# A change to a kernel

A Trainium2 kernel in raw Bass. Each change is traced through the code before it is run; then its result is given, and at the end why.

## The inputs

From the reference program:

~~~python
D_MODEL = 2048
BATCH = 1
SEQ = 256
DEPTH = 1
D_HGRN = D_MODEL // 2
HGRN_HEAD_DIM = 128
HGRN_HEADS = D_HGRN // HGRN_HEAD_DIM
D_CONV = D_MODEL - D_HGRN
D_MIX = D_HGRN + D_CONV
CONV_WIDTH = 3
CHUNK = 64
D_FF = -(-8 * D_MODEL // (3 * 256)) * 256
EPS = 1e-6
SPLIT_SIZES = (D_HGRN, D_HGRN, D_HGRN, D_HGRN, D_HGRN, D_CONV, D_CONV, D_CONV)
D_IN_PROJ = sum(SPLIT_SIZES)
SPLIT_OFFSETS = [int(o) for o in np.cumsum(SPLIT_SIZES)[:-1]]
N_HEADS_MLA = 8
Q_LORA_RANK = 512
KV_LORA_RANK = 512
QK_NOPE_DIM = 128
QK_ROPE_DIM = 64
QK_HEAD_DIM = QK_NOPE_DIM + QK_ROPE_DIM
V_HEAD_DIM = 128
MLA_WIDTH = N_HEADS_MLA * V_HEAD_DIM
N_HEADS_SB = 8
SB_HEAD_DIM = 128
SB_WIDTH = N_HEADS_SB * SB_HEAD_DIM
D_FF_2 = -(-8 * D_MODEL // (3 * 256)) * 256
D_IN = Q_LORA_RANK + KV_LORA_RANK + QK_ROPE_DIM + 3 * SB_WIDTH + 2 * D_MODEL
Q_BLOCK = 128
ROPE_THETA = 10000.0
_drawn_inputs = setup_inputs
def setup_inputs(seed=0):
    out = dict(first_inputs(seed))
    for name, value in second_inputs(seed + 1).items():
        if name != "x":
            out[name + "_2"] = value
    return out
def setup_inputs(seed=0):
    import zlib
    import numpy as np
    out = dict(_drawn_inputs(seed))
    spreads = {}
    factors = {'hgrn_norm_w': 6.934,
     'ffn_norm_w': 4.356,
     'final_norm_w': 2.677,
     'g_norm1_2': 7.138,
     'g_norm2_2': 4.209,
     'g_q_latent_2': 8.0,
     'g_kv_latent_2': 8.0,
     'g_q_head_2': 8.0,
     'g_k_head_2': 8.0}
    for name, (base, spread) in spreads.items():
        noise = np.random.default_rng([zlib.crc32(name.encode()), seed]).standard_normal(out[name].shape)
        drawn = base * np.exp(spread * noise) if base else spread * noise
        out[name] = __import__('jax').numpy.asarray(drawn.astype(out[name].dtype))
    for name, factor in factors.items():
        out[name] = (out[name] * factor).astype(out[name].dtype)
    return out
~~~

## The kernel

This version passes the check below. Parts that the changes do not touch are left out, as marked.

~~~python
from contextlib import ExitStack
from dataclasses import dataclass
import numpy as np
import concourse.bass as bass
from concourse import mybir
P = 128
S = 256
D = 2048
KT = D // P
EPS = 1e-6
BIG = -1.0e30
ALU = mybir.AluOpType
# ... lines 13 to 25 left out
KB = 1024
# ... lines 27 to 34 left out
    VEC_AT[_name] = NVEC
    NVEC += _w
# ... lines 37 to 43 stand in the diff
    name: str
    nb: int
    groups: tuple
    lhs: str
    kts: tuple = ()
    index: int = 0
def plan_blocks():
    blocks = []
    def add(kind, arg, name, nb, groups, lhs, kts=None):
# ... lines 53 to 61 left out
    at = {"q": 0, "ff": 2, "fb": 4, "i": 6, "gate": 8, "b": 10, "c": 12, "h": 14}
    for g in range(2):
        for kind in ("q", "ff", "fb", "i", "gate", "c", "h", "b"):
# ... lines 65 to 80 left out
    for i, key in enumerate(("qs", "ks")):
# ... lines 82 to 94 left out
        self.blocks = plan_blocks()
        self.at = {(b.kind,) + b.arg: b for b in self.blocks}
# ... lines 97 to 171 left out
        self.first, self.last, self.vis, self.split_at = {}, {}, {}, {d: -1 for d in range(AHEAD)}
# ... lines 173 to 185 left out
        self.buf, self.after, ring = {}, {}, []
# ... lines 187 to 233 left out
    def ev(self, name, *key):
        self.n[name] = self.n.get(name, 0) + 1
        if not self.real:
            assert (name,) + key not in self.value, (name, key)
            self.value[(name,) + key] = self.n[name]
        return self.of(name), 1
    def on(self, name, *key):
        if not self.real:
            return self.of(name), 1
        return self.of(name), self.value[(name,) + key]
    def again(self):
        self.real, self.n, self.banks = True, {}, 0
def two_block_kernel(nc, a, out):
    ctx = ExitStack()
    with ctx:
        def sem(name):
            return ctx.enter_context(nc.semaphore(name))
        pl = Plan({n: v.shape[0] for n, v in a.items()})
        bk = Counts(sem)
        ev, on = bk.ev, bk.on
# ... lines 254 to 256 left out
        def at(name, shape, dt, offset):
            assert offset + nbytes(shape) <= nc.sbuf_usable_end, (name, offset)
            return nc.alloc_sbuf_tensor_at(name, shape, dt, offset=offset)
# ... lines 260 to 270 left out
        hH = new("hH", [P, KT, S], F32R)
        hL = new("hL", [P, KT, S], F32R)
# ... lines 273 to 284 left out
        T2 = [new(f"two{i}", [P, 2, 512]) for i in range(2)]
        T = [t[:, m, :] for t in T2 for m in range(2)] + [new(f"tmp{i}", [P, 512]) for i in range(4, 7)]
        ada_at = take(4 * KB)
        AD = [at(f"adacc{i}", [P, 512], F32, ada_at + 2 * KB * i) for i in range(2)]
        arena = top[0]
        mix_at = top[0]
# ... lines 291 to 296 stand in the diff
        TA = new("TA", [P, 2048])
        TB = new("TB", [P, 1024])
# ... lines 299 to 304 left out
        U = new("U", [P, 4, S + 2])
# ... lines 306 to 308 left out
        aH = new("aH", [P, 24, S], F32R)
        aL_at = top[0]
        aL = new("aL", [P, 24, S], F32R)
        for i, kt in enumerate((20, 0, 4, 8)[:SPARE]):
# ... lines 313 to 319 left out
        FT = new("turned", [P, 2, 512])
# ... lines 321 to 334 left out
        qs = new("qs", [P, 8, S])
        ks = new("ks", [P, 8, S])
# ... lines 337 to 341 left out
        gl = [at(f"gl{i}", [P, 2, 512], F32, o) for i, o in enumerate(gl_at)]
# ... lines 343 to 352 left out
        def acc(b, m):
            return banks[2 * (b.index % 2) + m]
        def summed(b, m):
            return acc(b, m)[:, :].rearrange("p (a b) -> p b a", b=2)
        def plain(t):
            return t.rearrange("p (b a) -> p b a", b=2)
        def acc_free(b, m):
            return sem_acc[2 * (b.index % 2) + m], 1
        def acc_read(b, m):
            return sem_acc[2 * (b.index % 2) + m], pl.acc_n[b.index, m] + 1
        def next_bank(e, *key):
            n = bk.banks
            bk.banks += 1
            bk.bank[key] = n
            if n >= 4:
                e.wait_ge(sem_side[n % 4], n // 4)
            return banks[4 + n % 4]
        def side(*key):
            return banks[4 + bk.bank.get(key, 0) % 4]
        def side_free(*key):
            return sem_side[bk.bank.get(key, 0) % 4], 1
        def side_read(*key):
            n = bk.bank.get(key, 0) if not bk.real else bk.bank[key]
            return sem_side[n % 4], n // 4 + 1
# ... lines 377 to 387 left out
        def vc(name, i=0, n=1):
            return vec[:, VEC_AT[name] + i:VEC_AT[name] + i + n]
# ... lines 390 to 409 left out
        def f(ap):
            return ap.bitcast(F32)
        def v4(t):
# ... lines 413 to 422 stand in the diff
            ap = t[:, :, :]
            return bass.AP(tensor=ap.tensor, offset=ap.offset + base,
                           ap=[list(ap.ap[0]), [2 * h, n // (2 * h)], [1024 + h, 2], [1, h]])
        def narrow(t, side_by_side, lo):
# ... lines 427 to 432 left out
        def ffn_tmp(j, m):
            return T[2 * (j % 2) + m]
# ... lines 435 to 444 left out
        blocks = pl.blocks
        def live(s):
            for b in blocks:
                t = s - pl.last[b.index, 1] - 1
                if 0 <= t < LIFE:
# ... lines 450 to 459 stand in the diff
        EVT = ("q", "h", "b")
# ... lines 461 to 464 left out
        def tensor_program(e):
            def turn(o, i, n=P):
                return e.transpose(o, i, ident[0:n, 0:n])
            def turn_tokens(b, m, key):
# ... lines 469 to 471 left out
                ins.then_inc(*ev("pe_turn", *key))
            def turn_pair(src, k0, key):
                o = next_bank(e, *key)
                for i in range(2):
                    for m in range(2):
                        ins = turn(o[:, P * (2 * i + m):P * (2 * i + m) + P], src(m)[:, P * (k0 + i):P * (k0 + i) + P])
                ins.then_inc(*ev("pe_turn", *key))
# ... lines 479 to 484 stand in the diff
                    for m in range(2):
                        e.wait_ge(*acc_read(b, m))
                        turn_tokens(b, m, (b.index, m))
                elif kind in ("ff", "fb") and t in (2, 3):
                    e.wait_ge(*acc_read(b, t - 2))
                    turn_tokens(b, t - 2, (b.index, t - 2))
# ... lines 491 to 504 stand in the diff
                        turn_pair(lambda m: ev_tmp(b, m)[:, :], 2 * p2, (b.index, p2))
                elif kind == "kpe" and t == 1:
                    e.wait_ge(*acc_read(b, 0))
                    o = next_bank(e, b.index)
                    for m in range(2):
                        ins = turn(o[:, P * m:P * m + P], ev_tmp(b, 0)[:, P * m:P * m + P])
                    ins.then_inc(*ev("pe_turn", b.index))
# ... lines 512 to 579 left out
            def mla_head(h, t):
                if t == 0:
                    if h == 0:
                        e.wait_ge(*side_read("rope", "k", 1))
                        e.wait_ge(*side_read("rope", "q", 1))
                    o = next_bank(e, "mla", h, "score")
                    for lo, hi, qa, ke in ((0, 128, 0, 128), (128, 384, 128, 256)):
                        e.matmul(o[:, lo:hi], qn[:, h, qa:qa + P], kn[:, h, 0:ke], start=True, stop=False)
                        ins = e.matmul(o[:, lo:hi], qr[:, h, qa:qa + P], kr[:, h // 2, 0:ke], start=False, stop=True)
                    ins.then_inc(*ev("pe_head", "mla", h, "score"))
                else:
# ... lines 591 to 598 stand in the diff
                        *ev("pe_head", "sb", h, "score"))
                else:
                    values(h, vs, "sb", t, on("dve_head", "sb", h, "p"))
# ... lines 602 to 669 left out
            def left_here(b, i, ci, m):
# ... lines 671 to 674 left out
                elif b.kind == "out" and b.arg == (0,) and i == 0 and m == 0:
                    if kt < 8:
                        e.wait_ge(*side_read("hturn", kt // 4, kt % 4 // 2))
# ... lines 678 to 688 stand in the diff
                    if (kt, m) == (0, 1):
                        e.wait_ge(*on("dve_norm", w, "one", "lo"))
                    elif kt < 8:
                        e.wait_ge(*on("dve_norm", w, m, kt // 2, "lo"))
                    elif m == 0:
                        e.wait_ge(*on("dve_norm", w, kt // 4, kt % 4 // 2, "lo"))
                elif (b.kind == "uqr" or b.kind == "nope" and b.arg == ("k", 0)) and i == 0 and m == 0:
                    e.wait_ge(*side_read(pl.at["latent", 0 if b.kind == "uqr" else 1].index, ci))
                elif b.kind == "mla" and b.arg == (0,) and i == 0 and m == 0:
                    e.wait_ge(*on("dve_ya", ci))
# ... lines 699 to 706 stand in the diff
                c, ms, _ = pl.visits[v]
                b, ci, u, hf = pl.chunks[c]
# ... lines 709 to 746 left out
        def scalar_program(e):
# ... lines 748 to 779 left out
            def block_side(b, t):
                kind, end = b.kind, pl.last[b.index, 1]
                t -= late0(b)
                if t == 0 and kind in ("q", "ff", "fb", "i", "gate", "c", "b"):
# ... lines 784 to 786 left out
                    for m in range(2):
                        o, r = summed(b, m), sc(b_r1 + m)
                        if kind == "q":
                            e.activation(plain(ev_tmp(b, m)[:, :]), o, ACT.Sigmoid, bias=0.0, scale=r).then_inc(
                                *ev("act_sig", b.index, m))
                        elif kind == "gate":
                            e.activation(plain(Gg[:, m, :]), o, ACT.Sigmoid, bias=0.0, scale=r).then_inc(
                                *ev("act_sig", b.index, m))
                        elif kind == "i":
# ... lines 796 to 801 stand in the diff
                        d = tok_half(qT[:, :], m) if kind == "q" else U[:, :, 1 + P * m:1 + P * m + P]
                        e.copy(d, v4(side(b.index, m))).then_inc(*side_free(b.index, m))
                elif kind in ("ff", "fb") and t in (2, 3):
                    m, z = t - 2, int(kind == "ff")
                    bv = v4(side(b.index, m))
                    e.wait_ge(*on("pe_turn", b.index, m))
                    e.activation(tok_half(TA[:, 1024 * z:1024 * z + 1024], m), bv, ACT.Sigmoid, bias=0.0, scale=1.0)
                    e.activation(tok_half(Kx[:, 1 - z, :], m), bv, ACT.Sigmoid, bias=0.0, scale=-1.0).then_inc(
                        *side_free(b.index, m))
                elif kind == "b" and t == 3:
                    g = b.arg[0]
                    for m in range(2):
                        e.wait_ge(*side_read(b.index, m))
                        e.copy(mH[:, 8 + 4 * g:12 + 4 * g, P * m:P * m + P], v4(T[5 + m])).then_inc(
                            *ev("act_half", b.index, m))
                elif kind == "out" and t == 1:
                    j = b.arg[0]
                    for m in range(2):
# ... lines 820 to 826 stand in the diff
                    e.wait_ge(*visit(end))
                    if b.arg == (1, 0):
                        e.wait_ge(*on("pool_pow", "r2"))
# ... lines 830 to 857 stand in the diff
                        o = acc(b, m)[:, :]
                        e.wait_ge(*on("dve_fin", j, m, "s"))
                        e.activation(o, T[5 + m][:, :], ACT.Square, bias=0.0, scale=1.0, accum_out=sc(b_ss + 8 * m + j)).then_inc(
# ... lines 861 to 863 left out
                        e.activation(o, x[:, m, 512 * j:512 * j + 512], ACT.Square, bias=0.0, scale=1.0,
                                     accum_out=sc(b_ss + 8 * m + 4 + j)).then_inc(*acc_free(b, m))
# ... lines 866 to 909 left out
                elif kind == "nope" and t == 1:
                    for m in range(2):
                        if b.arg[1] == 1:
                            e.wait_ge(*on("dve_nope", pl.at["nope", b.arg[0], 0].index, "sum", m))
                        e.wait_ge(*acc_read(b, m))
                        e.activation(NS[m][:, :], ev_tmp(b, m)[:, :], ACT.Square, bias=0.0, scale=1.0).then_inc(
                            *ev("act_sq", b.index, m))
                elif kind == "nope" and t == 6:
                    which, n = b.arg
                    d = qn if which == "q" else kn
                    for m in range(2):
                        e.wait_ge(*on("pe_turn", b.index, m))
                        e.activation(d[:, 4 * n:4 * n + 4, P * m:P * m + P], v4(side(b.index, m)), ACT.Copy, bias=0.0,
                                     scale=vc("g_q_nope" if which == "q" else "g_k_nope")).then_inc(
# ... lines 924 to 929 stand in the diff
                    d, n = (qs if b.arg[0] == "qs" else ks), b.arg[1]
                    for m in range(2):
                        e.wait_ge(*on("pe_turn", b.index, m))
                        e.copy(d[:, 4 * n:4 * n + 4, P * m:P * m + P], v4(side(b.index, m))).then_inc(
                            *side_free(b.index, m))
# ... lines 935 to 940 stand in the diff
                        e.wait_ge(*on("pe_head", "sb", 7, "y"))
                    for m in range(2):
                        e.activation(plain(gl[i][:, m, :]), summed(b, m), ACT.Sigmoid, bias=0.0, scale=1.0).then_inc(
                            *acc_free(b, m))
                elif kind == "sb" and t in (2, 3):
                    m, j = t - 2, b.arg[0]
                    e.wait_ge(*on("pe_turn", b.index, m))
                    e.copy(hH[:, 4 * j:4 * j + 4, P * m:P * m + P], v4(side(b.index, m))).then_inc(
# ... lines 949 to 1001 left out
            def side_work(s):
# ... lines 1003 to 1007 left out
                if 5 <= s < 9:
                    for i in (2 * s - 10, 2 * s - 9):
                        e.activation(SQ[i][:, :], xT[:, 2 * i:2 * i + 2, :].rearrange("p a b -> p (a b)"), ACT.Square,
                                     bias=0.0, scale=1.0).then_inc(*ev("act_x0", i))
# ... lines 1012 to 1016 left out
                if s == ROPE0 + 4:
                    e.wait_ge(*on("dve_rope", "angle"))
                    for i in range(4):
                        ins = e.activation((sind, cosd)[i // 2][:, i % 2, 32:64], T[5][:, 32 * i:32 * i + 32], ACT.Sin,
                                           bias=0.0, scale=1.0)
# ... lines 1022 to 1060 left out
            def boundary(w, k):
# ... lines 1062 to 1105 left out
                elif k == 12:
                    for p in range(4):
                        e.wait_ge(*on("dve_norm", w, 0, p, "lo"))
                        if p == 0:
                            e.wait_ge(*on("pe_norm", w, 1, 0))
                            e.activation(AUX[0][:, 0:P], side("norm", w, 1, 0)[:, 0:P], ACT.Identity,
                                         bias=adaF[:, sh:sh + 1], scale=sc(b_A)).then_inc(*ev("act_norm", w, "one"))
# ... lines 1113 to 1137 left out
        def vector_program(e):
# ... lines 1139 to 1196 left out
            def squares_of_x(s):
# ... lines 1198 to 1218 left out
                elif s == 11:
                    e.wait_ge(*on("pe_x0"))
                    e.tensor_copy(sc(b_r1, 2), side("x0")[:, 0:2]).then_inc(*side_free("x0"))
                    e.wait_ge(*side_read("x0"))
                    mean(("r1",), b_r1, 2, D)
# ... lines 1224 to 1239 stand in the diff
                        if g == 0 and z and hd == 0:
                            e.wait_ge(*on("dve_small", "om"))
# ... lines 1242 to 1244 left out
                elif kind == "h" and t == 0:
                    c = pl.at["c", b.arg[0]]
                    e.wait_ge(*visit(end))
                    for m in range(2):
# ... lines 1249 to 1258 stand in the diff
                        for i in kts:
                            o, tap = T[5 + m][:, P * i:P * i + P], vc("conv_w", 8 * d + 4 * g + i)
                            u = U[:, i, P * m + d:P * m + d + P]
                            if d == 0:
                                ins = e.tensor_scalar(o, u, tap, None, ALU.mult)
                            else:
# ... lines 1265 to 1278 stand in the diff
                        sl = slice(P * m, P * m + P)
                        e.wait_ge(*on("act_half", b.index, m))
                        e.tensor_tensor(mL[:, kt, sl], v4(T[5 + m]), f(mH[:, kt, sl]), ALU.subtract).then_inc(
                            *ev("dve_conv", g, "lo", m))
                elif kind == "out" and t == 0:
# ... lines 1284 to 1287 left out
                    for m in range(2):
                        d = x[:, m, 512 * j:512 * j + 512]
                        e.tensor_tensor(plain(d), plain(d), summed(b, m), ALU.add).then_inc(*ev("dve_x1", b.index, m))
                elif kind == "out" and t == 2 and b.arg == (3,):
                    for m in range(2):
                        e.wait_ge(*acc_read(b, m))
                    e.tensor_reduce(sc(b_r2, 2), sc(ssq, 8).rearrange("p (a b) -> p a b", a=2), AX_X,
# ... lines 1295 to 1301 stand in the diff
                    if b.arg == (1, 0):
                        e.wait_ge(*on("pool_pow", "r2"))
                        e.tensor_tensor(sc(b_rr, 2), sc(b_r2, 2), sc(b_r2, 2), ALU.mult).then_inc(*ev("dve_small", "rr"))
                        e.wait_ge(*on("dve_small", "rr"))
                    for m in range(2):
                        d, o = plain(ffn_tmp(j, m)[:, :]), summed(b, m)
                        e.wait_ge(*on("act_sig", b.index, m))
                        if f_ == 1:
                            e.scalar_tensor_tensor(d, o, sc(b_rr + m), d, ALU.mult, ALU.mult).then_inc(*acc_free(b, m))
                        else:
                            e.tensor_tensor(d, o, d, ALU.mult).then_inc(*acc_free(b, m))
                elif kind == "fup" and t == 0:
                    f_, j = b.arg
# ... lines 1315 to 1351 stand in the diff
                    for m in range(2):
                        d = x[:, m, 512 * j:512 * j + 512]
                        e.tensor_tensor(plain(d), plain(d), summed(b, m), ALU.add).then_inc(*acc_free(b, m))
# ... lines 1355 to 1432 left out
                elif kind == "mla" and t == 0:
                    j = b.arg[0]
                    e.wait_ge(*visit(end))
                    for m in range(2):
                        if m == 0:
                            e.wait_ge(*acc_read(pl.at["gl", j], 1))
                        e.tensor_tensor(plain(ffn_tmp(j, m)[:, :]), summed(b, m), plain(gl[j][:, m, :]), ALU.mult).then_inc(
                            *acc_free(b, m))
                elif kind == "sb" and t == 0:
                    j = b.arg[0]
                    e.wait_ge(*visit(end))
                    e.wait_ge(*acc_read(pl.at["gl", j + 4], 1))
                    for m in range(2):
                        g = gl[4 + j][:, m, :]
                        e.tensor_tensor(plain(g), summed(b, m), plain(g), ALU.mult).then_inc(*acc_free(b, m))
                    for m in range(2):
# ... lines 1449 to 1455 stand in the diff
                    e.tensor_tensor(hL[:, kt, sl], v4(side(b.index, m)), f(hH[:, kt, sl]), ALU.subtract).then_inc(
                        *side_free(b.index, m))
                elif kind == "out2" and b.arg[0] < 3 and t == 0:
                    e.wait_ge(*visit(end))
                    if b.arg[0] == 0:
# ... lines 1461 to 1466 stand in the diff
                e.tensor_tensor(plain(s), plain(d), summed(b, m), ALU.add).then_inc(*ev("dve_fin", j, m, "s"))
                e.wait_ge(*on("dve_fin", j, m, "s"))
                e.tensor_tensor(d, s, fwB[:, sl], ALU.mult).then_inc(*ev("dve_fin", j, m, "x"))
            def gated_add(b, part, j, m):
                sl = slice(512 * j, 512 * j + 512)
# ... lines 1472 to 1532 left out
            def hgrn(g, u):
                lev = hlev(u) if u >= 6 else None
                if u == 0:
                    e.wait_ge(*on("dve_gates", g, 0, 5))
                    e.tensor_tensor(KC[:, :], Kx[:, 0, :], Kx[:, 1, :], ALU.add).then_inc(*ev("dve_hgrn", g, "kc"))
# ... lines 1538 to 1546 stand in the diff
                    e.wait_ge(*on("act_kc", g, lev))
                    if lev:
                        e.wait_ge(*on("dve_hgrn", g, lev - 1, "t"))
                    carry(g, lev, Kx, 0, 0, 1, "u3")
                    carry(g, lev, Kx, 1, 1, 0, "u4")
# ... lines 1552 to 1648 left out
                    e.scalar_tensor_tensor(s[:, 0:384], side("mla", h, "score")[:, 0:384], float(192.0 ** -0.5),
                                           amask[:, 0, :], ALU.mult, ALU.add).then_inc(*side_free("mla", h, "score"))
# ... lines 1651 to 1666 left out
                    e.scalar_tensor_tensor(s[:, 0:384], side("sb", h, "score")[:, 0:384], float(128.0 ** -0.5),
                                           amask[:, 1, :], ALU.mult, ALU.add).then_inc(*side_free("sb", h, "score"))
# ... lines 1669 to 1683 left out
                    e.tensor_tensor(ybL[:, h, :], side("sb", h, "y")[:, 0:S], f(ybH[:, h, :]), ALU.subtract).then_inc(
                        *side_free("sb", h, "y"))
            def boundary(w, k):
# ... lines 1687 to 1716 left out
                def halved(key, aux, k0, tl, n):
                    z = aux[:, 0:2 * n].rearrange("p (a b) -> p a b", a=2)
                    hi, lo = hH[:, k0:k0 + 2, tl], hL[:, k0:k0 + 2, tl]
# ... lines 1720 to 1723 left out
                def piece(m, p):
                    halved((m, p), AUX[p], 2 * p, slice(P * m, P * m + P), P)
# ... lines 1726 to 1748 left out
                elif k == 12:
                    hi, lo = hH[:, 0, P:S], hL[:, 0, P:S]
# ... lines 1751 to 1754 left out
                    hi, lo = hH[:, 1, P:S], hL[:, 1, P:S]
# ... lines 1756 to 1963 left out
def layout(inputs):
# ... lines 1965 to 1989 left out
    half = np.arange(32, dtype=np.float32)
# ... lines 1991 to 2017 left out
~~~

## The check

Each version is built for the chip and then run in the instruction-level simulator with its race detector on. The run must end, and the outputs must be finite and agree with the reference within bounds. A version can fail by a data race, a semaphore race, a deadlock, NaN or inf, wrong values, a read of memory that it has not written, or a refusal by the build. The simulator fills memory that was never written with NaN and refuses most reads of bytes that still belong to an earlier tile. The race detector takes semaphore waits and drains, with what follows from them, as order. Queue order serves between TensorE's matmuls and transposes, except in the row-tile case below; on another engine it does not order a compute instruction's write after an earlier compute instruction's read, whatever the distance. It also counts as data races, when nothing orders them, two engines on one PSUM bank and 32-partition quadrant, reads included; two matmuls from different row tiles of one tiling mode into one bank and quadrant; and two Pool instructions in which different Q7 cores both read or both write the same 16 partitions, the cores being counted from each operand's start partition. A wait on an engine's compute instruction covers its earlier compute instructions. Most reads of SBUF or PSUM bytes last written under another tensor's name are refused, padding included.

## Change 1, to the kernel above

~~~diff
--- before.py
+++ after.py
@@ -37,7 +37,7 @@
 PARTS = ((0, 6), (6, 11))
 ADA_BATCHES = (range(8), range(8, 16), range(16, 20), range(20, 24))
 XT_AT = (0, 2, 4, 6, 8, 10, 12, 16)
-@dataclass
+@dataclass(eq=False)
 class Block:
     kind: str
     arg: tuple
@@ -291,6 +291,8 @@
         mH = new("mH", [P, KT, S], F32R)
         mL = new("mL", [P, KT, S], F32R)
         xT = at("xT", [P, KT, S], F32, mix_at)
+        way = {k0: at(f"way{k0}", [P, 2, 512], F32, mix_at + 16 * KB + k0 * KB) for k0 in (8, 12)}
+        bT = at("bT", [P, 4, S], F32, mix_at + 8 * KB)
         Qx = at("Qx", [P, 2, 1024], F32, x_at)
         Kx = at("Kx", [P, 2, 1024], F32, x_at + 8 * KB)
         qT = new("qT", [P, 1024])
@@ -413,10 +415,10 @@
             return t[:, :].rearrange("p (a b) -> p a b", a=4)
         def v8(t):
             return t[:, :].rearrange("p (a b) -> p a b", a=8)
-        def by_token(ap):
-            return ap.rearrange("p k (i t) -> p i k t", t=32)
-        def in_turn(m):
-            return FT[:, m, :].rearrange("p (i k t) -> p i k t", i=4, k=4)
+        def flat(t):
+            return t.rearrange("p a b -> p (a b)")
+        def as_features(t):
+            return flat(t).rearrange("p (k s) -> p k s", k=4)
         def tok_half(t3, m):
             return t3.rearrange("p (a b) -> p a b", a=4)[:, :, P * m:P * m + P]
         def pair_ap(t, base, n, h):
@@ -450,10 +452,60 @@
                     yield b, t
         def late0(b):
             return 5 if b.index == 0 else 0
-        ups = [b for b in blocks if b.kind == "fup" and b.arg[1] + 1 not in (PARTS[0][1], PARTS[1][1])]
-        MOVES = tuple((q, i) for q in range(4) for i in range(4))
-        def moved(b, q, i):
-            return FT[32 * q:32 * q + 32, :, P * i:P * i + P], T2[b.arg[1] % 2][32 * i:32 * i + 32, :, P * q:P * q + P]
+        FAR = (("fup", None), ("sb", 3), ("out", 3), ("heads", None), ("q", None), ("ff", None), ("h", 1), ("b", 1))
+        def is_far(b):
+            return any(b.kind == kind and (n is None or b.arg[0] < n) for kind, n in FAR)
+        def last_up(b):
+            return b.kind == "fup" and b.arg[1] + 1 in (PARTS[0][1], PARTS[1][1])
+        def pace(b):
+            return (3, 1) if last_up(b) else (2, 1) if b.kind == "heads" else (3, 0)
+        def settled(b):
+            return 2 + -(-16 // sum(pace(b)))
+        def rows_at(b):
+            if b.kind in ("fup", "sb"):
+                return T2[b.arg[-1] % 2][:, :, :]
+            if b.kind == "out":
+                return x[:, :, 512 * b.arg[0]:512 * b.arg[0] + 512]
+            return T2[b.index % 2][:, :, :]
+        def between(b):
+            if b.kind in ("fup", "sb", "out"):
+                return FT[:, :, :]
+            if b.kind == "heads":
+                return gl[0][:, :, :] if b.arg == ("ks", 1) else T2[1 - b.index % 2][:, :, :]
+            k0 = 8 if (b.kind, b.arg[0]) == ("ff", 0) else 12
+            return way[k0][:, :, :]
+        def features_at(b):
+            n = b.arg[-1]
+            if b.kind in ("fup", "sb", "out"):
+                return as_features(T2[n % 2][:, :, :])
+            if b.kind == "heads":
+                return (qs if b.arg[0] == "qs" else ks)[:, 4 * n:4 * n + 4, :]
+            if b.kind == "q":
+                return qT[:, :].rearrange("p (k s) -> p k s", k=4)
+            if b.kind == "ff":
+                return Kx[:, 0, :].rearrange("p (k s) -> p k s", k=4)
+            if b.kind == "h":
+                return U[:, :, 1:S + 1]
+            return bT[:, :, :]
+        def pieces(b, t, who):
+            na, nd = pace(b)
+            first = (na + nd) * (t - 2) + (0 if who == "act" else na)
+            return [divmod(k, 4) for k in range(first, min(first + (na if who == "act" else nd), 16))]
+        def piece(b, q, i):
+            d = features_at(b)[32 * q:32 * q + 32, :, :].rearrange("p k (m i c) -> p m i k c", m=2, i=4)
+            r = between(b)[32 * i:32 * i + 32, :, :].rearrange("p m (k q c) -> p m q k c", k=4, q=4)
+            return d[:, :, i, :, :], r[:, :, q, :, :]
+        def halves_of(b):
+            k0 = 4 * (b.arg[0] if b.kind == "sb" else b.arg[1] - PARTS[b.arg[1] >= 6][0])
+            return [w[:, k0:k0 + 4, :] for w in ((hH, hL) if b.kind == "sb" else (aH, aL))]
+        def last_piece(b, t, who):
+            return pieces(b, t, who) and not any(pieces(b, t_, who) for t_ in range(t + 1, settled(b)))
+        far = [b for b in blocks if is_far(b)]
+        users = {b: prev for prev, b in zip(far, far[1:]) if (b.kind, b.arg) != ("ff", (0,))}
+        def await_moves(e, b):
+            e.wait_ge(*on("act_moved", b.index))
+            if pace(b)[1]:
+                e.wait_ge(*on("dve_moved", b.index))
         def hlev(u):
             lev = (u - 3) // 3 - 1
             return lev if u % 3 == 0 and -1 <= lev <= 6 else None
@@ -479,6 +531,8 @@
             def block_side(b, t):
                 kind = b.kind
                 t -= late0(b)
+                if is_far(b):
+                    return
                 if kind in EVT and t == 2:
                     if b.index == 0:
                         e.wait_ge(sem_ident, 16)
@@ -491,14 +545,6 @@
                 elif kind == "out" and t in (2, 3):
                     e.wait_ge(*on("dve_x1", b.index, 1))
                     turn_pair(lambda m: x[:, m, :], 4 * b.arg[0] + 2 * (t - 2), (b.index, t - 2))
-                elif kind == "fup" and t == 2 and b not in ups:
-                    f_, j = b.arg
-                    for m in range(2):
-                        e.wait_ge(*acc_read(b, m))
-                        o = next_bank(e, b.index, m)
-                        for k in range(4):
-                            ins = turn(o[:, P * k:P * k + P], ffn_tmp(j, m)[:, P * k:P * k + P])
-                        ins.then_inc(*ev("pe_turn", b.index, m))
                 elif kind == "latent" and t == 4:
                     for p2 in range(2):
                         e.wait_ge(*on("act_lat", b.index, 1))
@@ -591,8 +637,13 @@
                     values(h, vm, "mla", t, on("dve_head", "mla", h, "p"))
             def sb_head(h, t):
                 if t == 0:
-                    if h == 0:
-                        e.wait_ge(*side_read(pl.at["heads", "ks", 1].index, 1))
+                    if h % 4 == 0:
+                        for key in ("qs", "ks"):
+                            rows = pl.at["heads", key, h // 4]
+                            if is_far(rows):
+                                await_moves(e, rows)
+                            else:
+                                e.wait_ge(*side_read(rows.index, 1))
                     o = next_bank(e, "sb", h, "score")
                     e.matmul(o[:, 0:P], qs[:, h, 0:P], ks[:, h, 0:P], start=True, stop=True)
                     e.matmul(o[:, P:384], qs[:, h, P:S], ks[:, h, :], start=True, stop=True).then_inc(
@@ -678,11 +729,11 @@
                     elif kt % 4 == 0:
                         e.wait_ge(*on("dve_conv", kt // 4 - 2, "lo", 1))
                 elif b.kind == "fgate" and b.arg == (1, 0) and i == 0 and m == 0:
-                    e.wait_ge(*side_read(pl.at["out", kt // 4].index, kt % 4 // 2))
+                    rows = pl.at["out", kt // 4]
+                    e.wait_ge(*(on("dve_low", rows.index, kt % 4 // 2) if is_far(rows)
+                                else side_read(rows.index, kt % 4 // 2)))
                 elif b.kind == "fdown" and b.arg[2] == 0 and i == 0 and kt % 4 == 0 and m == 0:
-                    up = pl.at["fup", b.arg[0], PARTS[b.arg[1]][0] + kt // 4]
-                    for m_ in range(2):
-                        e.wait_ge(*(on("dve_aL", up.index, m_) if up in ups else side_read(up.index, m_)))
+                    e.wait_ge(*on("dve_low", pl.at["fup", b.arg[0], PARTS[b.arg[1]][0] + kt // 4].index))
                 elif (b.kind == "latent" and b.arg == (0,) or b.kind == "fgate" and b.arg == (2, 0)) and (
                         i == 0 or (kt, m) == (1, 1)):
                     w = 0 if b.kind == "latent" else 1
@@ -699,8 +750,12 @@
                 elif b.kind == "sb" and b.arg == (0,) and i == 0 and m == 0:
                     e.wait_ge(*side_read("sb", 2 * ci + 1, "y"))
                 elif b.kind == "out2" and b.arg == (0,) and i == 0 and m == 0 and kt % 4 == 0:
-                    e.wait_ge(*side_read(pl.at["sb", kt // 4].index, 0))
-                    e.wait_ge(*side_read(pl.at["sb", kt // 4].index, 1))
+                    rows = pl.at["sb", kt // 4]
+                    if is_far(rows):
+                        e.wait_ge(*on("dve_low", rows.index))
+                    else:
+                        e.wait_ge(*side_read(rows.index, 0))
+                        e.wait_ge(*side_read(rows.index, 1))
             def pairs(w, i):
                 return w[:, i, :].rearrange("p (b a) -> p a b", b=2)
             def products(v):
@@ -796,6 +851,38 @@
                             e.activation(plain(Vv[:, m, :]), o, ACT.Copy, bias=0.0, scale=r).then_inc(*acc_free(b, m))
                         else:
                             e.activation(plain(ev_tmp(b, m)[:, :]), o, ACT.Copy, bias=0.0, scale=r).then_inc(*acc_free(b, m))
+                elif is_far(b) and 2 <= t < settled(b):
+                    if t == 2:
+                        for m in range(2):
+                            e.wait_ge(*on("dve_turned", b.index, m))
+                    for q, i in pieces(b, t, "act"):
+                        ins = e.copy(*piece(b, q, i))
+                    if last_piece(b, t, "act"):
+                        ins.then_inc(*ev("act_moved", b.index))
+                elif is_far(b) and kind == "ff" and t == settled(b):
+                    e.wait_ge(*on("act_moved", b.index))
+                    e.activation(TA[:, 1024:2048], Kx[:, 0, :], ACT.Sigmoid, bias=0.0, scale=1.0).then_inc(
+                        *ev("act_gate", b.index, "f"))
+                    e.activation(Kx[:, 0, :], Kx[:, 0, :], ACT.Sigmoid, bias=0.0, scale=-1.0).then_inc(
+                        *ev("act_gate", b.index, "k"))
+                elif is_far(b) and kind == "b" and t == settled(b) + 1:
+                    k0 = 8 + 4 * b.arg[0]
+                    for m in range(2):
+                        e.wait_ge(*on("dve_conv", b.arg[0], "gated", m))
+                        e.copy(mH[:, k0:k0 + 4, P * m:P * m + P], v4(T[5 + m])).then_inc(*ev("act_half", b.index, m))
+                elif is_far(b) and kind == "out" and t in (8, 9):
+                    half, k0 = t - 8, 4 * b.arg[0]
+                    if half == 0:
+                        await_moves(e, b)
+                    for k in (2 * half, 2 * half + 1):
+                        ins = e.activation(hH[:, k0 + k, :], features_at(b)[:, k, :], ACT.Copy, bias=0.0,
+                                           scale=vc("ffn_norm_w", k0 + k))
+                    ins.then_inc(*ev("act_half", b.index, half))
+                elif is_far(b) and kind in ("fup", "sb") and t == settled(b):
+                    await_moves(e, b)
+                    e.copy(halves_of(b)[0], features_at(b)).then_inc(*ev("act_half", b.index))
+                elif is_far(b) and t >= 2 and kind != "out":
+                    return
                 elif kind in ("q", "h") and t == 2:
                     for m in range(2):
                         e.wait_ge(*on("pe_turn", b.index, m))
@@ -820,7 +907,7 @@
                         e.wait_ge(*on("dve_x1", b.index, m))
                         e.activation(acc(b, m)[:, :], x[:, m, 512 * j:512 * j + 512], ACT.Square, bias=0.0, scale=1.0,
                                      accum_out=sc(ssq + 4 * m + j)).then_inc(*acc_free(b, m))
-                elif kind == "out" and t in (2, 3):
+                elif kind == "out" and t in (2, 3) and not is_far(b):
                     scaled_high(hH, (b.index, t - 2), 4 * b.arg[0] + 2 * (t - 2), "ffn_norm_w")
                 elif kind == "fgate" and t == 0:
                     f_, j = b.arg
@@ -830,28 +917,6 @@
                     for m in range(2):
                         e.activation(plain(ffn_tmp(j, m)[:, :]), summed(b, m), ACT.Sigmoid, bias=0.0,
                                      scale=sc(b_r2 + m) if f_ == 1 else 1.0).then_inc(*ev("act_sig", b.index, m))
-                elif kind == "fup" and 2 <= t < 8 and b in ups:
-                    if t == 2:
-                        for m in range(2):
-                            e.wait_ge(*on("dve_turned", b.index, m))
-                    for q, i in MOVES[3 * t - 6:3 * t - 3]:
-                        ins = e.copy(*moved(b, q, i))
-                    if t == 7:
-                        ins.then_inc(*ev("act_moved", b.index))
-                elif kind == "fup" and t == 8 and b in ups:
-                    f_, j = b.arg
-                    k0 = 4 * (j - PARTS[j >= 6][0])
-                    e.wait_ge(*on("act_moved", b.index))
-                    for m in range(2):
-                        e.copy(by_token(aH[:, k0:k0 + 4, P * m:P * m + P]), in_turn(m)).then_inc(
-                            *ev("act_half", b.index, m))
-                elif kind == "fup" and t == 2 and b not in ups:
-                    f_, j = b.arg
-                    k0 = 4 * (j - PARTS[j >= 6][0])
-                    for m in range(2):
-                        e.wait_ge(*on("pe_turn", b.index, m))
-                        e.copy(aH[:, k0:k0 + 4, P * m:P * m + P], v4(side(b.index, m))).then_inc(
-                            *ev("act_half", b.index, m))
                 elif kind == "fdown" and b.arg[:2] == (1, 1) and b.arg[2] < 3 and t == 1:
                     j = b.arg[2]
                     for m in range(2):
@@ -924,6 +989,8 @@
                             *side_free(b.index, m))
                 elif kind == "heads" and t == 0:
                     e.wait_ge(*visit(end))
+                    if b in users and users[b].kind == "heads":
+                        await_moves(e, users[b])
                     for m in range(2):
                         e.copy(plain(ev_tmp(b, m)[:, :]), summed(b, m)).then_inc(*acc_free(b, m))
                 elif kind == "heads" and t == 2:
@@ -935,6 +1002,8 @@
                 elif kind == "gl" and t == (3 if b.arg[0] == 3 else 0):
                     i = b.arg[0]
                     e.wait_ge(*visit(end))
+                    if i == 0:
+                        await_moves(e, pl.at["heads", "ks", 1])
                     if i == 1:
                         e.wait_ge(*on("dve_ya", 3))
                     if i == 3:
@@ -1224,16 +1293,49 @@
             def block_side(b, t):
                 kind, end = b.kind, pl.last[b.index, 1]
                 t -= late0(b)
-                if kind in ("q", "gate") and t == 0:
+                if is_far(b) and t == 1:
+                    turned(b)
+                elif is_far(b) and 2 <= t < settled(b) and pace(b)[1]:
+                    if t == 2:
+                        for m in range(2):
+                            e.wait_ge(*on("dve_turned", b.index, m))
+                    for q, i in pieces(b, t, "dve"):
+                        ins = e.tensor_copy(*piece(b, q, i))
+                    if last_piece(b, t, "dve"):
+                        ins.then_inc(*ev("dve_moved", b.index))
+                elif is_far(b) and kind in ("fup", "sb") and t == settled(b) + 1:
+                    hi, lo = halves_of(b)
+                    e.wait_ge(*on("act_half", b.index))
+                    e.tensor_tensor(lo, features_at(b), f(hi), ALU.subtract).then_inc(*ev("dve_low", b.index))
+                elif is_far(b) and kind == "out" and t in (9, 10):
+                    half, k0 = t - 9, 4 * b.arg[0]
+                    e.wait_ge(*on("act_half", b.index, half))
+                    for k in (2 * half, 2 * half + 1):
+                        ins = e.scalar_tensor_tensor(hL[:, k0 + k, :], features_at(b)[:, k, :], vc("ffn_norm_w", k0 + k),
+                                                     f(hH[:, k0 + k, :]), ALU.mult, ALU.subtract)
+                    ins.then_inc(*ev("dve_low", b.index, half))
+                elif is_far(b) and kind == "b" and t == settled(b):
+                    g = b.arg[0]
+                    for m in range(2):
+                        e.wait_ge(*on("act_moved", b.index))
+                        e.wait_ge(*on("dve_conv", g, m, 3, 2))
+                        e.tensor_tensor(v4(T[5 + m]), v4(T[5 + m]), features_at(b)[:, :, P * m:P * m + P], ALU.mult).then_inc(
+                            *ev("dve_conv", g, "gated", m))
+                elif kind in ("q", "gate") and t == 0:
                     for m in range(2):
                         o, r = summed(b, m), sc(b_r1 + m)
                         d = plain(ev_tmp(b, m)[:, :] if kind == "q" else Gg[:, m, :])
                         e.wait_ge(*on("act_sig", b.index, m))
                         e.scalar_tensor_tensor(d, o, r, d, ALU.mult, ALU.mult).then_inc(*acc_free(b, m))
-                elif kind in ("ff", "fb") and t in (4, 5):
+                elif kind in ("ff", "fb") and t - (settled(b) - 3 if is_far(b) else 0) in (4, 5):
                     z, g = int(kind == "ff"), b.arg[0]
-                    for m in range(2):
-                        e.wait_ge(*side_read(b.index, m))
+                    t -= settled(b) - 3 if is_far(b) else 0
+                    if is_far(b):
+                        e.wait_ge(*on("act_gate", b.index, "f"))
+                        e.wait_ge(*on("act_gate", b.index, "k"))
+                    else:
+                        for m in range(2):
+                            e.wait_ge(*side_read(b.index, m))
                     for hd in (0, 1) if t == 4 else (2, 3):
                         col, sl = (0 if z else 8) + 4 * g + hd, slice(S * hd, S * hd + S)
                         d, k = TA[:, 1024 * z:1024 * z + 1024][:, sl], Kx[:, 1 - z, sl]
@@ -1249,10 +1351,14 @@
                         e.wait_ge(*acc_read(c, m))
                         e.scalar_tensor_tensor(plain(ev_tmp(b, m)[:, :]), summed(b, m), sc(b_r1 + m),
                                                plain(ev_tmp(c, m)[:, :]), ALU.mult, ALU.mult).then_inc(*acc_free(b, m))
-                elif kind == "h" and t in (3, 4, 8, 9):
-                    g, m, half = b.arg[0], int(t >= 8), (t - 3) % 5
+                elif kind == "h" and t - (settled(b) - 3 if is_far(b) else 0) in ((3, 4, 5, 6) if is_far(b) else (3, 4, 8, 9)):
+                    t -= settled(b) - 3 if is_far(b) else 0
+                    g, m = b.arg[0], int(t >= (5 if is_far(b) else 8))
+                    half = (t - 3) % 2 if is_far(b) else (t - 3) % 5
                     kts = [2 * half, 2 * half + 1]
-                    if t == 3:
+                    if t == 3 and is_far(b):
+                        await_moves(e, b)
+                    elif t == 3:
                         e.wait_ge(*side_read(b.index, 0))
                         e.wait_ge(*side_read(b.index, 1))
                     for d in range(3):
@@ -1265,14 +1371,14 @@
                                 e.wait_ge(*on("dve_conv", g, m, i, d - 1))
                                 ins = e.scalar_tensor_tensor(o, u, tap, o, ALU.mult, ALU.add)
                             ins.then_inc(*ev("dve_conv", g, m, i, d))
-                elif kind == "b" and t == 2:
+                elif kind == "b" and t == 2 and not is_far(b):
                     g = b.arg[0]
                     for m in range(2):
                         e.wait_ge(*on("pe_turn", b.index, m))
                         e.wait_ge(*on("dve_conv", g, m, 3, 2))
                         e.tensor_tensor(v4(T[5 + m]), v4(T[5 + m]), v4(side(b.index, m)), ALU.mult).then_inc(
                             *side_free(b.index, m))
-                elif kind == "b" and t == 4:
+                elif kind == "b" and t == (settled(b) + 2 if is_far(b) else 4):
                     g = b.arg[0]
                     kt = slice(8 + 4 * g, 12 + 4 * g)
                     for m in range(2):
@@ -1295,7 +1401,7 @@
                                     ALU.add).then_inc(*ev("dve_small", "x1"))
                     e.wait_ge(*on("dve_small", "x1"))
                     mean(("r2",), b_r2, 2, D)
-                elif kind == "out" and t in (3, 4):
+                elif kind == "out" and t in (3, 4) and not is_far(b):
                     scaled_low(hH, hL, (b.index, t - 3), 4 * b.arg[0] + 2 * (t - 3), "ffn_norm_w")
                 elif kind == "fgate" and t == 0:
                     f_, j = b.arg
@@ -1315,37 +1421,8 @@
                     e.wait_ge(*visit(end))
                     for m in range(2):
                         e.wait_ge(*acc_read(pl.at["fgate", f_, j], m))
-                        if b not in ups:
-                            d = plain(ffn_tmp(j, m)[:, :])
-                            e.tensor_tensor(d, summed(b, m), d, ALU.mult).then_inc(*acc_free(b, m))
-                            continue
-                        if ups.index(b):
-                            e.wait_ge(*on("dve_aL", ups[ups.index(b) - 1].index, m))
-                        for i in range(2):
-                            s = ffn_tmp(j, m)[:, S * i:S * i + S].rearrange("p (k q c) -> p k q c", k=2, q=4)
-                            d = FT[:, m, :].rearrange("p (q k c) -> p k q c", q=4, k=4)[:, 2 * i:2 * i + 2, :, :]
-                            o = acc(b, m)[:, :].rearrange("p (k q c i) -> p i k q c", k=2, q=4, i=2)[:, i, :, :, :]
-                            ins = e.tensor_tensor(d, o, s, ALU.mult)
-                        ins.then_inc(*acc_free(b, m))
-                elif kind == "fup" and t == 1 and b in ups:
-                    for m in range(2):
-                        e.wait_ge(*acc_read(b, m))
-                        e.transpose(ffn_tmp(b.arg[1], m)[:, :], FT[:, m, :]).then_inc(*ev("dve_turned", b.index, m))
-                elif kind == "fup" and t == 9 and b in ups:
-                    f_, j = b.arg
-                    k0 = 4 * (j - PARTS[j >= 6][0])
-                    for m in range(2):
-                        hi, lo = (by_token(w[:, k0:k0 + 4, P * m:P * m + P]) for w in (aH, aL))
-                        e.wait_ge(*on("act_half", b.index, m))
-                        e.tensor_tensor(lo, in_turn(m), f(hi), ALU.subtract).then_inc(*ev("dve_aL", b.index, m))
-                elif kind == "fup" and t == 3 and b not in ups:
-                    f_, j = b.arg
-                    k0 = 4 * (j - PARTS[j >= 6][0])
-                    for m in range(2):
-                        sl = slice(P * m, P * m + P)
-                        e.wait_ge(*on("act_half", b.index, m))
-                        e.tensor_tensor(aL[:, k0:k0 + 4, sl], v4(side(b.index, m)), f(aH[:, k0:k0 + 4, sl]),
-                                        ALU.subtract).then_inc(*side_free(b.index, m))
+                        d = plain(ffn_tmp(j, m)[:, :])
+                        e.tensor_tensor(d, summed(b, m), d, ALU.mult).then_inc(*acc_free(b, m))
                 elif kind == "fdown" and b.arg[:2] == (1, 0) and t == 0:
                     j = b.arg[2]
                     e.wait_ge(*visit(end))
@@ -1449,7 +1526,7 @@
                         s, g = ffn_tmp(j, m)[:, :], gl[4 + j][:, m, :]
                         e.wait_ge(*acc_read(b, m))
                         e.tensor_tensor(s, s, g, ALU.add).then_inc(*ev("dve_merge", j, m))
-                elif kind == "sb" and t in (3, 4):
+                elif kind == "sb" and t in (3, 4) and not is_far(b):
                     m, j = t - 3, b.arg[0]
                     sl, kt = slice(P * m, P * m + P), slice(4 * j, 4 * j + 4)
                     e.wait_ge(*on("act_half", b.index, m))
@@ -1461,6 +1538,20 @@
                         e.wait_ge(*on("act_x2"))
                     for m in range(2):
                         gated_add(b, 2, b.arg[0], m)
+            def turned(b):
+                for m in range(2):
+                    if b.kind == "sb":
+                        e.wait_ge(*on("dve_merge", b.arg[0], m))
+                    elif b.kind == "out":
+                        e.wait_ge(*on("dve_x1", b.index, m))
+                    else:
+                        e.wait_ge(*acc_read(b, m))
+                if (b.kind, b.arg) == ("heads", ("ks", 1)):
+                    e.wait_ge(*on("pe_head", "mla", 7, "y"))
+                elif b in users:
+                    await_moves(e, users[b])
+                for m in range(2):
+                    e.transpose(between(b)[:, m, :], rows_at(b)[:, m, :]).then_inc(*ev("dve_turned", b.index, m))
             def final_norm(b, m):
                 j = b.arg[2]
                 d, s, sl = x[:, m, 512 * j:512 * j + 512], T[5 + m][:, :], slice(512 * j, 512 * j + 512)
@@ -1538,9 +1629,7 @@
                 elif u in (1, 2):
                     z = u - 1
                     if z == 0:
-                        q = pl.at["q", g].index
-                        e.wait_ge(*side_read(q, 0))
-                        e.wait_ge(*side_read(q, 1))
+                        await_moves(e, pl.at["q", g])
                     e.tensor_tensor(Qx[:, z, :], qT[:, :], TA[:, 1024 * z:1024 * z + 1024], ALU.mult).then_inc(
                         *ev("dve_hgrn", g, "q", z))
                 elif lev is not None:
~~~

### Trace

1. Hunks in order.
 - `@dataclass(eq=False)`: Block hashes by identity, for the dict `users`.
 - `way[8]`, `way[12]` (4 KiB each) over mL kt 8..11 and 12..15; `bT` (4 KiB) over mH kt 8..11.
 - `flat`, `as_features` replace `by_token`, `in_turn`.
 - Tables: `FAR`, `pace`, `settled`, `rows_at`, `between`, `features_at`, `pieces`, `piece`, `users`, `await_moves`.
 - PE: far blocks return early; waits of `sb_head`, `fgate`, `fdown`, `out2` are replaced.
 - ACT: move copies, gates for ff, halves for b, out, fup, sb; waits at heads t 0 and gl 0.
 - DVE: `turned` at t 1, moves, lows, gating from bT, shifted h and b times, fup simplified, the q wait in `hgrn`.

2. `pieces` by hand. Pace (3, 0): settled = 2 + 6 = 8; t=2 gives k 0,1,2; t=4 gives 6,7,8; t=7 gives range(15, 16), one piece. Pace (3, 1): settled 6; t=2 gives ACT 0..2 and DVE 3; t=5 gives 12..14 and 15. Pace (2, 1): t=2 gives ACT 0,1 and DVE 2; t=7 gives ACT 15 and DVE range(17, 16), empty. `last_piece` is then true for DVE at t=6 (k=14) and falsy at t=7, where `ins` is not used. All 16 pieces occur once, with one increment per engine.

3. Does the move land the right element? The DVE transposes 32x32 blocks, so rows[32i+c, 128k+32q+r] goes to between[32i+r, 128k+32q+c]. `piece` copies that to partition 32q+r, chunk k, column 128m+32i+c. That is feature 128k+32q+r of token 128m+32i+c. Both views are [32, 2, 4, 32], three free dims. Values are right.

4. Is `between` free when `turned` writes? way[12] serves q0, h0, b0, q1, ff1; way[8] serves ff0 alone. For h0, `users` gives ff0, whose last ACT move, the one that signals, comes after q0's, and a wait on ACT covers earlier ones. b0 waits for h0, q1 for b0, ff1 for q1. q0 runs 5 steps late, which explains why ff0 has its own way and no wait. Closed by `await_moves(e, users[b])`.

5. FT for out, fup and sb follows the same chain. With pace (3, 1) the DVE also reads FT; `await_moves` then waits `dve_moved` too, which covers the DVE's own write after read. Where FT sits against buffers of the other phases depends on lines left out.

6. bT and mH share bytes. ACT writes bT at t 2..7; DVE reads half m at t 8 after `act_moved`, and increments "gated", m. ACT writes `mH[:, k0:k0 + 4, P * m:P * m + P]` at t 9 after `on("dve_conv", b.arg[0], "gated", m)`. The halves match byte for byte. mL kt 8..11 is written at t 10 after `act_half`, an ACT instruction later than ff0's reads of way[8]. Ordered.

7. fup: transposes T2[j%2] to FT, moves back into T2[j%2]. The transpose read of T2 precedes ACT's writes through `dve_turned`. DVE's piece writes into T2 also wait on `dve_turned` at t 2. `e.copy(halves_of(b)[0], ...)` follows both moves; the low half follows `act_half`. fdown waits `dve_low`, which exists for every fup since `("fup", None)` makes all far. For j below 10, the next use of T2[j%2] by ACT comes after `dve_turned` of fup j+1, later in the DVE queue than low j. No gap.

8. out: hH in two halves at t 8, 9, lows at t 9, 10 under `dve_low` with key half; the PE's fgate (1, 0) waits with `kt % 4 // 2`. Keys agree. out 3 is not far and keeps `side_read`. The far out lines need t up to 10, and q0 raw t up to 12; LIFE is in lines left out.

9. heads: ACT at t 0 waits the previous heads block's moves before writing its rows, since T2[1 - index%2] was that block's way. ks 1 goes through gl[0] after `pe_head mla 7 y`; gl 0 waits those moves before it overwrites gl[0]. Whether the DVE has issued its share of MLA head 7 by that point cannot be read from the printed lines.

10. ff, the block whose gates changed most. Before, both sigmoids read PSUM `bv` and wrote TA and Kx, so source and destinations were distinct. Now the raw features go to `Kx[:, 0, :]` by ACT moves. At t 8:
 `e.wait_ge(*on("act_moved", b.index))`
 `e.activation(TA[:, 1024:2048], Kx[:, 0, :], ACT.Sigmoid, ... scale=1.0)` increments `act_gate` "f"
 `e.activation(Kx[:, 0, :], Kx[:, 0, :], ACT.Sigmoid, ... scale=-1.0)` increments `act_gate` "k".
 The first reads 1024 fp32 of Kx row 0 on 128 partitions; the second writes those same 4 KiB per partition. Is the write ordered after the first's read? Both are on ScalarE. Between compute instructions queue order counts only on TensorE; on another engine it does not order a write after an earlier read, at any distance. The `act_moved` wait precedes both, so it covers only the move copies. No wait on `act_gate` "f" stands between the two on ACT; "f" and "k" are waited only by the DVE at t 9 and 10, after the fact.

11. Could another line order that pair? The second's own read of Kx is a read beside a read, no help. The loop `live` may put other blocks' code around, but these two activations are consecutive in one branch. The Trainium skill's ScalarE page describes a strict FIFO queue and says back-to-back ACTIVATEs overlap by about 93 ns; FIFO issue does not by itself show the first complete before the second writes here. Elsewhere the kernel does wait in such a place: `final_norm` reads d into s, waits `on("dve_fin", j, m, "s")`, and then writes d. So this pair is open, for ff 0 first and again for ff 1.

12. Remaining: the DVE's gates at t 9, 10 wait both `act_gate` keys; `hgrn` u 0 still waits `dve_gates`, and u 1 waits q's moves, all ACT, emitted long before. h at t 8..11 awaits moves before the taps read U. No further fault shows.

13. Weighing: the write of `Kx[:, 0, :]` after an unordered read by the preceding activation is present on every schedule and is met at ff 0, early in the kernel. Values would likely come out right, but the race detector would report it. LIFE, the MLA head timing and FT's place are unseen and cannot carry a verdict. Forecast: a data race.

Verdict before the run: it fails with a data race (chance of passing: 8 in 100).

### Result

The version passed the check.

## Why change 1 passed

A near version failed with a data race:

~~~text
RaceCondition: Single-core race (core 0)
WRITE(two1_77) without proper synchronization with prior op READ(two1_77) which is DVE instruction #1354, but this WRITE is only synchronized with DVE instructions through #1353.
Prior Instruction I-19813 : DVE TensorCopy out=[dt.float32@qs_126_set+131168:[[2048, 32], [128, 2], [256, 4], [1, 32]]] in=[dt.float32@two1_77_set+98368:[[1024, 32], [128, 8], [1, 32]]] 
Current Instruction I-15295 : ACT TensorCopy wait:S[s_visit]>=495 out=[dt.float32@two1_77_set:[[1024, 128], [1, 512]]] in=[dt.float32@bank2_set:[[512, 128], [1, 2], [2, 256]]]  update:S[s_acc2]++1
~~~

From that version to this one:

~~~diff
--- before.py
+++ after.py
@@ -472,5 +472,5 @@
                 return FT[:, :, :]
             if b.kind == "heads":
-                return T2[1 - b.index % 2][:, :, :]
+                return gl[0][:, :, :] if b.arg == ("ks", 1) else T2[1 - b.index % 2][:, :, :]
             k0 = 8 if (b.kind, b.arg[0]) == ("ff", 0) else 12
             return way[k0][:, :, :]
@@ -990,4 +990,6 @@
                 elif kind == "heads" and t == 0:
                     e.wait_ge(*visit(end))
+                    if b in users and users[b].kind == "heads":
+                        await_moves(e, users[b])
                     for m in range(2):
                         e.copy(plain(ev_tmp(b, m)[:, :]), summed(b, m)).then_inc(*acc_free(b, m))
@@ -1001,4 +1003,6 @@
                     i = b.arg[0]
                     e.wait_ge(*visit(end))
+                    if i == 0:
+                        await_moves(e, pl.at["heads", "ks", 1])
                     if i == 1:
                         e.wait_ge(*on("dve_ya", 3))
@@ -1543,5 +1547,7 @@
                     else:
                         e.wait_ge(*acc_read(b, m))
-                if b in users:
+                if (b.kind, b.arg) == ("heads", ("ks", 1)):
+                    e.wait_ge(*on("pe_head", "mla", 7, "y"))
+                elif b in users:
                     await_moves(e, users[b])
                 for m in range(2):
~~~

The place closest to breaking is the borrowed row buffer of the far `heads` blocks. `between(b)` for such a block, in this version all but `("ks", 1)`, is the other `T2`, which the next `heads` block fills at t 0.

The near version lacked the wait there. Its message names ACT TensorCopy I-15295 writing two1 from a bank. The earlier reader is DVE TensorCopy I-19813, from two1 to qs, DVE #1354, and ACT was ordered only through #1353. By its offsets (partition 96 of two1, partition 64 of qs) the reader is piece q=2, i=3. That is k=11, the DVE's share at t 5 of the block ("qs", 0).

This version adds `if b in users and users[b].kind == "heads": await_moves(e, users[b])` before the copy. With pace (2, 1), `await_moves` waits `act_moved` and `dve_moved`. The latter fires on k=14, and by the check's rule a wait on an engine's compute instruction covers its earlier compute instructions, k=11 included.

The pair the trace blamed, two activations on `Kx[:, 0, :]`, drew no report. No printed wait separates them, so the message-free pass conflicts with the check's stated rule. A likely reason is that the second activation itself reads exactly the bytes it writes, making that read the one its write is judged against; not run separately.

On a chip. No chip run of this version is shown, and a pass in the simulator leaves that open.

The trace in hindsight. The verdict went wrong in steps 11 and 13; the lines and the rule that step 10 quotes are as printed. Step 10 weighed `e.activation(Kx[:, 0, :], Kx[:, 0, :], ACT.Sigmoid, ...)` only as a write after another instruction's read, and step 13 took a report as near certain because the pair is "present on every schedule". The printed operands show an in-place instruction over the same range as the earlier read, on one strict FIFO engine. Step 11 dismissed the second read as no help without establishing how the detector treats it; the pass shows that the stated rule alone did not settle this pair.

Step 11's comparison proves nothing either: the wait it names is there, but in `final_norm` the wait on "s" is needed because the next instruction reads `s`, so it shows nothing about a write after a read. Step 11 also credits the strict FIFO queue to the wrong page: the ScalarE page gives the 93 ns overlap, while the strict FIFO order stands on the TensorE and PSUM pages.

Step 9 did reach the line that mattered, but gave it one clause and never ran the DVE pieces of ("qs", 0) against the next copy. Step 7 asserted "later in the DVE queue than low j" without showing the spacing of the blocks. The counts in steps 2 and 3 hold.

To carry over. When a move is shared between two engines and its source buffer is reused by a third step, check that the reuse waits for both movers' last piece. Do not rate an in-place instruction behind a read of the same range on the same FIFO engine as a certain report.
